# Later turn slots for the streamed modulation sums, with a separate latest slot for up and down stages and a four-deep ada_sums buffer

A Trainium2 kernel in raw Bass, reviewed for correctness before it was run.

## The reference

~~~python
import jax, jax.numpy as jnp
from jax import lax
import numpy as np
D_MODEL = 1024
BATCH = 1
SEQ = 256
DEPTH = 2
GRID_W = 64
CTX_LEN = 256
EPS = 1e-6
D_FF = 2816
LRU_WIDTH = 512
LRU_HEADS = 8
LRU_HEAD_DIM = LRU_WIDTH // LRU_HEADS
CONV_WIDTH = 4
CONV_LEFT = 2
RG_C = 8.0
MLP_GROUPS = 4
MLP_GROUP_DIM = 128
MLP_WIDTH = MLP_GROUPS * MLP_GROUP_DIM
CHUNK = 128
ROWS_PER_CHUNK = CHUNK // GRID_W
MIX_WIDTH = LRU_WIDTH + MLP_WIDTH
IN_PROJ_WIDTH = 2 * LRU_WIDTH + 2 * MLP_WIDTH
N_MOD = 9
kernel_name = "hybrid_rglru_chunkmlp_macaron_dit"
def rmsnorm(x, g):
    x32 = x.astype(jnp.float32)
    y = x32 * lax.rsqrt(jnp.mean(x32 * x32, axis=-1, keepdims=True) + EPS)
    return (y * g.astype(jnp.float32)).astype(x.dtype)
def layernorm(x, g):
    x32 = x.astype(jnp.float32)
    mu = jnp.mean(x32, axis=-1, keepdims=True)
    xc = x32 - mu
    y = xc * lax.rsqrt(jnp.mean(xc * xc, axis=-1, keepdims=True) + EPS)
    return (y * g.astype(jnp.float32)).astype(x.dtype)
def modulate(z, shift, scale):
    return z * (1.0 + scale) + shift
def swiglu(z, w_in, w_out):
    gate, up = jnp.split(z @ w_in, 2, axis=-1)
    return (jax.nn.silu(gate) * up) @ w_out
def short_conv(x, w, b):
    n = x.shape[1]
    xp = jnp.pad(x, ((0, 0), (CONV_LEFT, CONV_WIDTH - 1 - CONV_LEFT), (0, 0)))
    y = b
    for k in range(CONV_WIDTH):
        y = y + xp[:, k:k + n] * w[k]
    return y
def rglru_coeffs(xc, w_r, b_r, w_i, b_i, lam):
    bsz, n, _ = xc.shape
    xh = xc.reshape(bsz, n, LRU_HEADS, LRU_HEAD_DIM)
    r = jax.nn.sigmoid(jnp.einsum("bnhd,hde->bnhe", xh, w_r).reshape(bsz, n, LRU_WIDTH) + b_r)
    i = jax.nn.sigmoid(jnp.einsum("bnhd,hde->bnhe", xh, w_i).reshape(bsz, n, LRU_WIDTH) + b_i)
    log_a = (-RG_C * r * jax.nn.softplus(-lam)).astype(jnp.float32)
    a = jnp.exp(log_a)
    b = jnp.sqrt(-jnp.expm1(2.0 * log_a)) * (i * xc).astype(jnp.float32)
    return a, b
def _combine(left, right):
    a_l, b_l = left
    a_r, b_r = right
    return a_l * a_r, a_r * b_l + b_r
def linear_scan(a, b, h0, reverse):
    a_cum, h = lax.associative_scan(_combine, (a, b), reverse=reverse, axis=1)
    return h + a_cum * h0[:, None, :]
def lru_scans(xl, conv_w, conv_b, w_r, b_r, w_i, b_i, lam, h0_f, h0_b):
    xc = short_conv(xl, conv_w, conv_b)
    a_f, b_f = rglru_coeffs(xc, w_r[0], b_r[0], w_i[0], b_i[0], lam[0])
    h_f = linear_scan(a_f, b_f, h0_f, reverse=False)
    a_b, b_b = rglru_coeffs(xc, w_r[1], b_r[1], w_i[1], b_i[1], lam[1])
    h_b = linear_scan(a_b, b_b, h0_b, reverse=True)
    return h_f, h_b
def spatial_gating(u, v, norm_g, w_s, b_s, n_chunks):
    bsz = v.shape[0]
    v = layernorm(v, norm_g)
    vc = v.reshape(bsz, n_chunks, CHUNK, MLP_GROUPS, MLP_GROUP_DIM)
    z = jnp.einsum("gpq,bnqgc->bnpgc", w_s, vc) + b_s.T[None, None, :, :, None]
    return u * z.reshape(u.shape)
def mix_out(p, h_f, h_b, sgu_norm_g, sgu_w, sgu_b, w_out, n_chunks):
    gl = p[..., LRU_WIDTH:2 * LRU_WIDTH]
    u = p[..., 2 * LRU_WIDTH:2 * LRU_WIDTH + MLP_WIDTH]
    v = p[..., 2 * LRU_WIDTH + MLP_WIDTH:]
    y_lru = (h_f + h_b).astype(p.dtype) * jax.nn.gelu(gl)
    y_sgu = spatial_gating(u, v, sgu_norm_g, sgu_w, sgu_b, n_chunks)
    return jnp.concatenate([y_lru, y_sgu], axis=-1) @ w_out
def setup_inputs(seed: int = 0) -> dict:
    key = jax.random.key(seed)
    ks = jax.random.split(key, 32)
    f32 = jnp.float32
    def nrm(k, shape, s):
        return jax.random.normal(k, shape, f32) * s
    def gain(k, shape):
        return 1.0 + 0.02 * jax.random.normal(k, shape, f32)
    u = jax.random.uniform(ks[20], (DEPTH, 2, LRU_WIDTH), f32, minval=0.9, maxval=0.999)
    a0 = u ** (1.0 / RG_C)
    lru_lambda = jnp.log(a0) - jnp.log1p(-a0)
    return {
        "x": nrm(ks[0], (BATCH, SEQ, D_MODEL), 1.0),
        "c": nrm(ks[1], (BATCH, D_MODEL), 1.0),
        "ctx": nrm(ks[2], (BATCH, CTX_LEN, D_MODEL), 1.0),
        "c_ctx": nrm(ks[3], (D_MODEL,), 1.0),
        "w_ada": nrm(ks[4], (DEPTH, D_MODEL, N_MOD * D_MODEL), 0.5 * D_MODEL ** -0.5),
        "b_ada": nrm(ks[5], (DEPTH, N_MOD * D_MODEL), 0.02),
        "ffn1_norm_g": gain(ks[6], (DEPTH, D_MODEL)),
        "ffn1_w_in": nrm(ks[7], (DEPTH, D_MODEL, 2 * D_FF), D_MODEL ** -0.5),
        "ffn1_w_out": nrm(ks[8], (DEPTH, D_FF, D_MODEL), D_FF ** -0.5),
        "mix_norm_g": gain(ks[9], (DEPTH, D_MODEL)),
        "w_in_mix": nrm(ks[10], (DEPTH, D_MODEL, IN_PROJ_WIDTH), D_MODEL ** -0.5),
        "lru_conv_w": nrm(ks[11], (DEPTH, CONV_WIDTH, LRU_WIDTH), CONV_WIDTH ** -0.5),
        "lru_conv_b": nrm(ks[12], (DEPTH, LRU_WIDTH), 0.02),
        "lru_w_r": nrm(ks[13], (DEPTH, 2, LRU_HEADS, LRU_HEAD_DIM, LRU_HEAD_DIM), LRU_HEAD_DIM ** -0.5),
        "lru_b_r": nrm(ks[14], (DEPTH, 2, LRU_WIDTH), 0.02),
        "lru_w_i": nrm(ks[15], (DEPTH, 2, LRU_HEADS, LRU_HEAD_DIM, LRU_HEAD_DIM), LRU_HEAD_DIM ** -0.5),
        "lru_b_i": nrm(ks[16], (DEPTH, 2, LRU_WIDTH), 0.02),
        "lru_lambda": lru_lambda,
        "sgu_norm_g": gain(ks[17], (DEPTH, MLP_WIDTH)),
        "sgu_w": nrm(ks[18], (DEPTH, MLP_GROUPS, CHUNK, CHUNK), CHUNK ** -0.5),
        "sgu_b": nrm(ks[19], (DEPTH, MLP_GROUPS, CHUNK), 0.02),
        "w_out_mix": nrm(ks[21], (DEPTH, MIX_WIDTH, D_MODEL), MIX_WIDTH ** -0.5),
        "ffn2_norm_g": gain(ks[22], (DEPTH, D_MODEL)),
        "ffn2_w_in": nrm(ks[23], (DEPTH, D_MODEL, 2 * D_FF), D_MODEL ** -0.5),
        "ffn2_w_out": nrm(ks[24], (DEPTH, D_FF, D_MODEL), D_FF ** -0.5),
        "final_norm_g": gain(ks[25], (D_MODEL,)),
    }
def reference(x, c, ctx, c_ctx, w_ada, b_ada, ffn1_norm_g, ffn1_w_in, ffn1_w_out,
              mix_norm_g, w_in_mix, lru_conv_w, lru_conv_b, lru_w_r, lru_b_r, lru_w_i,
              lru_b_i, lru_lambda, sgu_norm_g, sgu_w, sgu_b, w_out_mix,
              ffn2_norm_g, ffn2_w_in, ffn2_w_out, final_norm_g):
    bsz, n_lat, _ = x.shape
    rows = n_lat // GRID_W
    n_chunks_lat = rows // ROWS_PER_CHUNK
    n_chunks_ctx = CTX_LEN // CHUNK
    zeros_state = jnp.zeros((bsz, LRU_WIDTH), jnp.float32)
    sc = jax.nn.silu(c)
    scc = jax.nn.silu(c_ctx)[None, :]
    h, hc = x, ctx
    for l in range(DEPTH):
        last = l == DEPTH - 1
        m = jnp.split((sc @ w_ada[l] + b_ada[l])[:, None, :], N_MOD, axis=-1)
        mc = jnp.split((scc @ w_ada[l] + b_ada[l])[:, None, :], N_MOD, axis=-1)
        h = h + 0.5 * m[2] * swiglu(modulate(rmsnorm(h, ffn1_norm_g[l]), m[0], m[1]),
                                    ffn1_w_in[l], ffn1_w_out[l])
        hc = hc + 0.5 * mc[2] * swiglu(modulate(rmsnorm(hc, ffn1_norm_g[l]), mc[0], mc[1]),
                                       ffn1_w_in[l], ffn1_w_out[l])
        lru_p = (lru_conv_w[l], lru_conv_b[l], lru_w_r[l], lru_b_r[l],
                 lru_w_i[l], lru_b_i[l], lru_lambda[l])
        zc = modulate(rmsnorm(hc, mix_norm_g[l]), mc[3], mc[4])
        if not last:
            pc = zc @ w_in_mix[l]
            hf_c, hb_c = lru_scans(pc[..., :LRU_WIDTH], *lru_p, zeros_state, zeros_state)
            hc = hc + mc[5] * mix_out(pc, hf_c, hb_c, sgu_norm_g[l], sgu_w[l], sgu_b[l],
                                      w_out_mix[l], n_chunks_ctx)
        else:
            hf_c, hb_c = lru_scans(zc @ w_in_mix[l][:, :LRU_WIDTH], *lru_p,
                                   zeros_state, zeros_state)
        z = modulate(rmsnorm(h, mix_norm_g[l]), m[3], m[4])
        p = z @ w_in_mix[l]
        hf, hb = lru_scans(p[..., :LRU_WIDTH], *lru_p, hf_c[:, -1], hb_c[:, 0])
        h = h + m[5] * mix_out(p, hf, hb, sgu_norm_g[l], sgu_w[l], sgu_b[l],
                               w_out_mix[l], n_chunks_lat)
        h = h + 0.5 * m[8] * swiglu(modulate(rmsnorm(h, ffn2_norm_g[l]), m[6], m[7]),
                                    ffn2_w_in[l], ffn2_w_out[l])
        if not last:
            hc = hc + 0.5 * mc[8] * swiglu(modulate(rmsnorm(hc, ffn2_norm_g[l]), mc[6], mc[7]),
                                           ffn2_w_in[l], ffn2_w_out[l])
    return rmsnorm(h, final_norm_g)
_drawn_inputs = setup_inputs
def setup_inputs(seed=0):
    import zlib
    import numpy as np
    out = dict(_drawn_inputs(seed))
    spreads = {}
    factors = {'ffn1_norm_g': 8.0,
     'mix_norm_g': 3.915,
     'lru_b_r': 37.353,
     'lru_b_i': 32.555,
     'sgu_norm_g': 8.0,
     'sgu_b': 8.0,
     'ffn2_norm_g': 8.0,
     'final_norm_g': 7.949,
     'lru_conv_b': 3.174}
    for name, (base, spread) in spreads.items():
        noise = np.random.default_rng([zlib.crc32(name.encode()), seed]).standard_normal(out[name].shape)
        drawn = base * np.exp(spread * noise) if base else spread * noise
        out[name] = __import__('jax').numpy.asarray(drawn.astype(out[name].dtype))
    for name, factor in factors.items():
        out[name] = (out[name] * factor).astype(out[name].dtype)
    return out
~~~

## The kernel before

This version passed the check below.

Parts that the change does not touch are left out, as marked.

~~~python
from contextlib import ExitStack
import numpy as np
import concourse.bass as bass
from concourse import mybir
F32 = mybir.dt.float32
F32R = mybir.dt.float32r
ACT = mybir.ActivationFunctionType
ALU = mybir.AluOpType
AX_X = mybir.AxisListType.X
P = 128
D = 1024
KD = D // P
SEQ = 256
T = 512
DFF = 2816
KF = DFF // P
DEPTH = 2
LT = 4
NMOD = 9
EPS = 1e-6
RING = 4
SLOT = 8 * P
UP_SLOTS = 2 * KF
DOWN_SLOTS = 24
IN_SLOTS = 16
OUT_SLOTS = 8
LAYER_SLOTS = 2 * (UP_SLOTS + DOWN_SLOTS) + IN_SLOTS + OUT_SLOTS
SLOTS = DEPTH * LAYER_SLOTS
ADA_ORDER = [(0, 2), (0, 3), (0, 4), (0, 5), (0, 6), (0, 7), (0, 8), (1, 0), (1, 1), (1, 2),
             (1, 3), (1, 4), (1, 5), (1, 6), (1, 7), (1, 8)]
assert sorted(ADA_ORDER) == [(l, m) for l in range(DEPTH) for m in range(NMOD)][2:]
UP_MODS = {(0, 0): 4, (0, 1): 3, (1, 0): 3, (1, 1): 0}
DOWN_MODS = {(0, 0): 2, (0, 1): 2, (1, 0): 2, (1, 1): 0}
RING_FROM = 4
TURN_LAG = 10
TURN_BY = UP_SLOTS - 7
FOLD_AT = (1, 4)
GATE_LAG = 3
GATE_HIGH_AT = (1, 2, 5, 7)
GATE_LOW_AT = (0, 1, 5, 7)
SIDE = 3
SWEEP_LAG = 2
X_PIECES = 4
WARM_UP = 2
SUMS_DIRECT = 2
ADA_RING = 2
OUT_PIECES = (slice(0, 1), slice(1, 3), slice(3, 6))
OUT_LAST = slice(6, 8)
LAT0 = 112
Y_ORDER = [(0, 1, 2, 3, 4, 5, 6, 7), (0, 1, 2, 4, 5, 6, 7, 3)]
C_CVEC = 0
C_BADA = C_CVEC + KD * 2
C_GAIN = C_BADA + DEPTH * NMOD * KD
C_CONV = C_GAIN + (DEPTH * 3 + 1) * KD
C_BR = C_CONV + DEPTH * 5 * LT
C_BI = C_BR + DEPTH * 2 * LT
C_LAM = C_BI + DEPTH * 2 * LT
C_SGU = C_LAM + DEPTH * 2 * LT
N_PAR = C_SGU + DEPTH * LT
def schedule():
    at, slot, mod, ffn, tile = {}, 0, 0, 0, 0
    for l in range(DEPTH):
        for i, part in enumerate(("ffn0", "mix", "ffn1")):
            n = 3 * l + i
            at["norm", n] = dict(mod=mod)
            if part == "mix":
                at[l, "in"] = dict(slot=slot)
                slot += IN_SLOTS
                at[l, "out"] = dict(slot=slot, tile=tile)
                slot += OUT_SLOTS
            else:
                f = int(part[3])
                at[l, "up", f] = dict(slot=slot, mod=mod, ffn=ffn, mods=UP_MODS[l, f], first=RING_FROM)
                slot += UP_SLOTS
                mod += UP_MODS[l, f]
                at[l, "down", f] = dict(slot=slot, mod=mod, ffn=ffn, tile=tile, mods=DOWN_MODS[l, f], first=0)
                slot += DOWN_SLOTS
                mod += DOWN_MODS[l, f]
                ffn += 1
            tile += KD
    assert slot == SLOTS and mod == len(ADA_ORDER)
    return at
AT = schedule()
def build(nc, x_t, params, head_w, ada_w, weights, gate_w, sgu_w, sgu_b, out):
    with ExitStack() as ctx:
        def sb(name, shape, dt=F32, scope=ctx):
            return scope.enter_context(nc.sbuf_tensor(name, shape, dt))
        def sem(name):
            return ctx.enter_context(nc.semaphore(name))
        res = sb("res", [P, KD, T])
        with ExitStack() as down_scope:
            down_acc = [sb(f"down_acc{i}", [P, 2, D], F32, down_scope) for i in range(2)]
        with ExitStack() as end_scope:
            final = sb("final", [P, KD, SEQ], F32, end_scope)
        z_hi = sb("z_hi", [P, KD, T], F32R)
        z_lo = sb("z_lo", [P, KD, T], F32R)
        raw = sb("raw", [P, RING, SLOT])
        w_hi = sb("w_hi", [P, RING, SLOT], F32R)
        w_lo = sb("w_lo", [P, RING, SLOT], F32R)
        ada_raw = sb("ada_raw", [P, ADA_RING, D])
        bd = ada_raw.rearrange("p r (b c) -> p (r b) c", c=P)
        ada_turned = sb("ada_turned", [P, 2 * KD, 32])
        ada_sums = sb("ada_sums", [P, 2, 2 * KD])
        scr = sb("scr", [P, 3, T])
        mods = sb("mods", [P, DEPTH * NMOD * KD, 2])
        n_gain = sb("n_gain", [P, DEPTH * 3, KD, 2])
        n_shift = sb("n_shift", [P, DEPTH * 3, KD, 2])
        gates = sb("gates", [P, DEPTH * 3, KD, 2])
        par = sb("par", [P, N_PAR])
        c_cols = sb("c_cols", [P, KD, 32])
        ident = sb("ident", [P, P])
        ones = sb("ones", [P, P])
        lam_t = sb("lam_t", [P, 6, DEPTH * 2 * LT])
        half_b = sb("half_b", [P, 2, DEPTH * 2 * LT])
        tok = sb("tok", [P, 4])
        tokr = sb("tokr", [P, 4])
        mhalf = sb("mhalf", [P, 8])
        eps = mhalf[:, 4:5]
        bn6 = sb("bn6", [P, 4, 6])
        bn2 = sb("bn2", [P, 4, 2])
        warm = sb("warm", [P, 1])
        base_gain = sb("base_gain", [P, KD])
        with ExitStack() as head_scope:
            ada_head = sb("ada_head", [P, KD, KD * 2 * P], F32, head_scope)
            head_sq = sb("head_sq", [P, KD, T], F32, head_scope)
        with ExitStack() as up_scope:
            sb("up_h_hi", [P, KF - 4, T], F32, up_scope)
            up_acc = [sb("up_acc0", [P, 2, D], F32, up_scope)]
            sb("up_h_lo", [P, KF - 4, T], F32, up_scope)
            up_acc.append(sb("up_acc1", [P, 2, D], F32, up_scope))
        with ExitStack() as ffn_scope:
            h_hi = sb("h_hi", [P, KF, T], F32R, ffn_scope)
            h_lo = sb("h_lo", [P, KF, T], F32R, ffn_scope)
        with ExitStack() as y_scope:
            y_hi = sb("y_hi", [P, KD, T], F32R, y_scope)
            y_lo = sb("y_lo", [P, KD, T], F32R, y_scope)
        with ExitStack() as y_scope:
            sb("y_before", [P, 34 * T - 16], F32, y_scope)
            y_hi_alone = sb("y_hi_alone", [P, KD, SEQ], F32R, y_scope)
            y_lo_alone = sb("y_lo_alone", [P, KD, SEQ], F32R, y_scope)
        def over(name):
            with ExitStack() as scope:
                return sb(name, [P, SLOT], F32R, scope)
        ahead_hi, ahead_lo = [None] * 3, [None] * 3
        ahead_hi[1] = over("w_hi_row5")
        l_s = sb("l_s", [P, 4, T])
        ahead_lo[1] = over("w_lo_row5")
        l_q = sb("l_q", [P, 4, T])
        ahead_hi[2] = over("w_hi_row6")
        l_bx = sb("l_bx", [P, 4, T])
        ahead_lo[2] = over("w_lo_row6")
        l_a = sb("l_a", [P, 4, T])
        with ExitStack() as gate_scope:
            sb("y_lru_first", [P, 2, T], F32, gate_scope)
# ... lines 155 to 173 left out
        bank = [ctx.enter_context(nc.psum_tensor(f"bank{i}", [P, 512], F32)) for i in range(8)]
# ... lines 175 to 184 left out
        halves_folded, quarters_folded = sem("halves_folded"), sem("quarters_folded")
        turned, summed, mods_ready = sem("turned"), sem("summed"), sem("mods_ready")
        head_in = [sem(f"head_in{i}") for i in range(KD)]
        head_sum, head_mm, head_turned = sem("head_sum"), sem("head_mm"), sem("head_turned")
        x_in = [sem(f"x_in{i}") for i in range(X_PIECES)]
        par_in, out_done, mix_in, bd_in = sem("par_in"), sem("out_done"), sem("mix_in"), sem("bd_in")
        const_ready, cvec_ready = sem("const_ready"), sem("cvec_ready")
        prepped, pool_chain, dve_chain, act_chain = sem("prepped"), sem("pool_chain"), sem("dve_chain"), sem("act_chain")
        silu_ready, hid_ready = sem("silu_ready"), sem("hid_ready")
        hid_hi_ready, hid_lo_ready = sem("hid_hi_ready"), sem("hid_lo_ready")
        res_ready, sq_ready, sqsum_ready = sem("res_ready"), sem("sq_ready"), sem("sqsum_ready")
        lat_done, res_lat_ready, sq_lat_ready = sem("lat_done"), sem("res_lat_ready"), sem("sq_lat_ready")
        total_ready = sem("total_ready")
        ss_done, var_ready, rstd_ready = sem("ss_done"), sem("var_ready"), sem("rstd_ready")
        bcast_done = sem("bcast_done")
        gain_ready, base_gain_ready = sem("gain_ready"), sem("base_gain_ready")
        inverse_ready, again_done = sem("inverse_ready"), sem("again_done")
        final_ready, final_last_ready = sem("final_ready"), sem("final_last_ready")
        zt_ready, z_hi_ready, z_ready = sem("zt_ready"), sem("z_hi_ready"), sem("z_ready")
        copy_ready, xc_ready, gate_mm = sem("copy_ready"), sem("xc_ready"), sem("gate_mm")
        split_hi_ready, split_lo_ready = sem("split_hi_ready"), sem("split_lo_ready")
        ti_ready, exp_ready = sem("ti_ready"), sem("exp_ready")
        sqrt_ready, scan_ready = sem("sqrt_ready"), sem("scan_ready")
        gelu_ready, vvar_ready, vrstd_ready = sem("gelu_ready"), sem("vvar_ready"), sem("vrstd_ready")
        vn_ready, spatial_mm, zz_ready = sem("vn_ready"), sem("spatial_mm"), sem("zz_ready")
        y_ready, y_hi_ready, y_lo_ready = sem("y_ready"), sem("y_hi_ready"), sem("y_lo_ready")
        lam_ready, bd_zero, pad_zero = sem("lam_ready"), sem("bd_zero"), sem("pad_zero")
        block = ctx.enter_context(nc.Block())
        COLS = (slice(0, SEQ), slice(SEQ, T))
        LATENT, CONTEXT, BOTH = (COLS[0], COLS[0]), (COLS[1], COLS[1]), (slice(0, T), slice(0, T))
        ALONE = (COLS[0], slice(LAT0, LAT0 + SEQ))
        def all_of(n_streams):
            return BOTH if n_streams == 2 else ALONE
        def y_of(l):
            return (y_hi_alone, y_lo_alone, COLS[0]) if l == DEPTH - 1 else (y_hi, y_lo, slice(0, T))
        def y_count(l, k):
            return KD * l + Y_ORDER[l].index(k) + 1
        def row_cols(n, s):
            return COLS[s] if streams(dft(n)) == 2 else ALONE[1]
        HID0 = 2
        MODS0 = 1
        HID_LO0 = 1
        def dft(n):
            return SEQ if n >= 5 else T
        def gate_banks(l, u):
            return pa[2:4] if l == DEPTH - 1 and u % 2 else [p_ada, p_misc]
        def streams(width):
            return 1 if width == SEQ else 2
        def halves(n):
            return sum(streams(dft(i)) for i in range(n))
        def ring_piece(at, t):
            m, k = divmod(t - at["first"], KD)
            return (at["mod"] + m, k) if 0 <= m < at["mods"] else None
        def turn_of(at, t):
            for m in range(at["mods"]):
                if t == min(at["first"] + KD * m + TURN_LAG, TURN_BY):
                    return at["mod"] + m
            return None
        def acc_count(mod, k, st):
            return mod * 2 * (KD - 1) + (k - 1) * 2 + st + 1
        def quarter(g):
            first = (g % 2) * D + (g // 2) * 512
            return slice(first, first + 512)
        def acc_of(at, mod):
            return (down_acc if at["first"] == 0 else up_acc)[(mod - at["mod"]) % 2]
        def pieces(n):
            both = range(streams(dft(n)))
            return [(k, s) for k in range(KD) for s in both] if n == 0 else [(k, s) for s in both for k in range(KD)]
        def z_piece(n, k, s):
            return KD * halves(n) + pieces(n).index((k, s)) + 1
        def split_rows(n):
            return () if n == 0 or streams(dft(n)) == 1 else (6, 7) if n % 3 == 2 else (7,)
        def split_before(n):
            return sum(len(split_rows(i)) for i in range(n))
        def pool_sums(n):
            return sum(6 if len(split_rows(i)) < 2 else 5 for i in range(1, n + 1))
        def tail_bank(d, s, n):
            if n % 3 == 2 and d < 2:
                return (p_ada, p_misc)[d]
            if n == 3 * DEPTH - 1 and d in (4, 5):
                return pa[d - 4]
            return po[d % 2] if s == 0 or d not in split_rows(n) else pa[3] if d == KD - 1 else p_ada
        @block.sync
        def _(sp):
            def slot_dma(s, r):
                if isinstance(s, int) and s >= SLOTS:
                    return
                if not isinstance(s, int) or s >= RING:
                    sp.wait_ge(lo_ready, s - (RING - 1))
                src = weights[s] if isinstance(s, int) else weights[bass.ds(s, 1)].rearrange("a p n -> p (a n)")
                sp.dma_start(raw[:, r, :], src).then_inc(raw_in[r], 16)
            def piece_dma(at, t):
                row = ring_piece(at, t)
                if row is None:
                    return
                mod, k = row
                u = mod * KD + k
                if u >= ADA_RING:
                    m, kk = divmod(u - ADA_RING, KD)
                    if kk == 0:
                        sp.wait_ge(acc_first, 2 * m + 2)
                    else:
                        sp.wait_ge(acc_done, acc_count(m, kk, 1))
                sp.dma_start(ada_raw[:, u % ADA_RING, :], ada_w[u]).then_inc(ada_in[u % ADA_RING], 16)
            def stage(base):
                def body(i):
                    for q in range(4):
# ... lines 292 to 303 left out
            for k in range(KD):
                sp.dma_start(ada_head[:, k, :], head_w[k]).then_inc(head_in[k], 16)
                if k in (0, 1, 2, 7):
                    q = min(k, RING - 1)
                    slot_dma(q, q)
            for s in range(RING, 8):
                slot_dma(s, s % RING)
            for l in range(DEPTH):
                for f in range(2):
                    up, down = AT[l, "up", f], AT[l, "down", f]
                    if l == DEPTH - 1 and f == 1:
                        run(stage(up["slot"]), UP_SLOTS // 4, 0)
                        run(stage(down["slot"]), DOWN_SLOTS // 4, 2)
                        continue
                    for t in range(UP_SLOTS):
                        piece_dma(up, t + ADA_RING)
                        piece_dma(down, t + ADA_RING - UP_SLOTS)
                        slot_dma(up["slot"] + 8 + t, t % RING)
                    for t in range(DOWN_SLOTS):
                        piece_dma(down, t + ADA_RING)
                        slot_dma(down["slot"] + 8 + t, t % RING)
# ... lines 325 to 328 left out
                    if f == 0:
                        sp.wait_ge(slot_done, down["slot"] + DOWN_SLOTS)
                        sp.dma_start(ws[:], sgu_w[l]).then_inc(mix_in, 16)
                        sp.dma_start(bs[:], sgu_b[l].partition_broadcast(P)).then_inc(mix_in, 16)
# ... lines 333 to 348 left out
        def _(pe):
            def product(bank, blk, r, x_hi, x_lo, k, part, start, stop, ahead=None):
# ... lines 351 to 356 left out
                return m
            def sums(dst, src, s, start, stop):
                for j in range(2):
                    m = 2 * s + j
                    mm = pe.matmul(dst[:, j:j + 1], scr[:, src, m * P:(m + 1) * P], ones[:, 0:1],
                                   start=start and j == 0, stop=stop, skip_group_check=True)
                return mm
# ... lines 364 to 492 left out
            def up_stage(l, f):
# ... lines 494 to 509 left out
                if at["mods"]:
                    for t in range(4, UP_SLOTS):
                        slot(t // 4, t % 4)
                else:
                    with pe.Fori(1, UP_SLOTS // 4) as i:
                        for p in range(4):
                            slot(i, p)
# ... lines 517 to 712 left out
        def _(act):
# ... lines 714 to 752 left out
                                   bias=n_shift[:, n, k, s:s + 1]).then_inc(z_hi_ready, 1)
                if not split_rows(n):
                    for k, s in pieces(n):
                        z_high(k, s)
                        if n == 3 * DEPTH - 1 and k == 4:
                            split_hi(base + 3, 3)
                        if n == 0 and s == 1:
                            for q in {0: (1,), 1: (2,), 6: (3,)}.get(k, ()):
                                split_hi(q, q)
                        if n == 0 and s == 1 and k == 4:
                            act.wait_ge(lam_ready, 1)
                            act.activation(lam_t[:, 1, :], lam_t[:, 0, :], ACT.Exp, scale=-1.0).then_inc(lam_ready, 1)
                    act.activation(warm[:], ones[:, 0:1], ACT.Silu)
                    return
                def weight(q):
                    act.wait_ge(slot_done, base - 3 + q)
                    split_hi(base + q, q)
                for d in split_rows(n):
                    square_half(d, n, 0)
                if split_rows(n)[0] == 7:
                    weight(1)
                    z_high(0, 0)
                    z_high(1, 0)
                    weight(2)
                    z_high(2, 0)
                    z_high(3, 0)
                    square_half(7, n, 1)
                else:
                    weight(2)
                    square_half(6, n, 1)
                    for k in range(4):
                        z_high(k, 0)
                    square_half(7, n, 1)
                for k in range(4, KD):
                    z_high(k, 0)
                weight(3)
                for k in range(KD):
                    z_high(k, 1)
            def ring_acts(at, t):
                row = ring_piece(at, t)
                if row is not None and row[1] == 0:
                    mod = row[0]
                    act.wait_ge(ada_in[0], 16 * (mod * KD // ADA_RING + 1))
                    if mod >= 2:
                        act.wait_ge(turned, 4 * (mod - 1))
                    for st in range(2):
                        act.activation(acc_of(at, mod)[:, st, :], ada_raw[:, 0, :], ACT.Copy,
                                       scale=c_cols[:, 0, st:st + 1]).then_inc(acc_first, 1)
                mod = turn_of(at, t - 1)
                if mod is not None:
                    act.wait_ge(summed, mod + 1)
                    src = ada_sums[:, mod % 2, :].rearrange("p (b j) -> p b j", j=4)
                    for g in range(4):
                        rows = slice(mod * KD + 4 * (g // 2), mod * KD + 4 * (g // 2) + 4)
                        for j in range(4):
                            act.activation(mods[32 * j:32 * j + 32, rows, g % 2], src[32 * g:32 * g + 32, :, j],
                                           ACT.Copy).then_inc(mods_ready, 1)
            def up_stage(l, f):
                at = AT[l, "up", f]
                w = dft(3 * l + 2 * f)
                for t in range(UP_SLOTS):
                    q, jj = t % 4, t // 2
                    j = at["ffn"] * KF + jj
                    act.wait_ge(slot_done, at["slot"] + t + 1)
                    split_hi(at["slot"] + t + 4, q)
                    if q % 2 == 0:
                        act.activation(scr[:, q // 2, 0:w], pa[q][:, 0:w], ACT.Silu).then_inc(silu_ready, 1)
                    else:
                        act.wait_ge(hid_ready, HID0 + 1 + j)
                        act.activation(h_hi[:, jj, all_of(streams(w))[1]], scr[:, 2, 0:w], ACT.Copy).then_inc(hid_hi_ready, 1)
                    ring_acts(at, t)
            def down_stage(l, f):
                at = AT[l, "down", f]
                n = 3 * l + 2 * f + 1
                for q in range(DOWN_SLOTS - (3 if split_rows(n) else 0)):
                    act.wait_ge(slot_done, at["slot"] + q + 1)
                    if q == DOWN_SLOTS - 1:
                        square(KD - 1, n)
                    split_hi(at["slot"] + q + 4, q % 4)
                    if q % 3 == 2 and q < DOWN_SLOTS - 1:
                        square(q // 3, n)
                    if n == 3 * DEPTH and q == 5:
                        act.activation(warm[:], ones[:, 0:1], ACT.Sqrt)
                    if q % 3 == 2 and n == 3 * DEPTH:
                        act.wait_ge(sq_ready, KD * n + q // 3 + 1)
                        by_gain(q // 3)
                    ring_acts(at, q)
                norm(n, at["slot"] + DOWN_SLOTS)
            def gate_hi(t):
                if t >= 2:
                    act.wait_ge(gate_mm, 2 * (t - 1))
                act.wait_ge(xc_ready, t + 1)
                act.activation(xc_high[:, t % 2, :], xc[:, t, :], ACT.Copy).then_inc(split_hi_ready, 1)
            def weight_ahead(slot, i):
                act.wait_ge(raw_in[i], 16 * (slot // RING + 1))
                if i > 0:
                    act.wait_ge(scan_ready, 4 * (DEPTH - 1) + 3)
                act.activation(ahead_hi[i][:], raw[:, i, :], ACT.Copy).then_inc(hi_ready, 1)
            def in_stage(l):
                at = AT[l, "in"]
                wl = SEQ if l == DEPTH - 1 else T
                ns = wl // SEQ
                if l == 0:
# ... lines 856 to 859 left out
                for q in range(IN_SLOTS):
# ... lines 861 to 914 left out
                    for k in rows.get(q, ()):
# ... lines 916 to 919 left out
                        act.wait_ge(y_ready, y_count(l, k))
                        src = y_lru if k < 4 else y_sgu
                        high, _, cols = y_of(l)
                        act.activation(high[:, k, cols], src[:, k % 4, 0:wl], ACT.Copy).then_inc(y_hi_ready, 1)
            def out_stage(l):
                at = AT[l, "out"]
# ... lines 926 to 940 left out
                    square(7, n)
                    root(n)
                    split_hi(after + 2, 2)
                    act.wait_ge(slot_done, after)
                    norm(n, after)
                    return
                for q in range(OUT_SLOTS - len(split_rows(n))):
                    act.wait_ge(slot_done, at["slot"] + q + 1)
                    if q == OUT_SLOTS - 1:
                        square(q, n)
                    split_hi(at["slot"] + q + 4, q % 4)
                    if q < OUT_SLOTS - 1:
                        square(q, n)
                norm(n, at["slot"] + OUT_SLOTS)
            act.wait_ge(const_ready, 1)
            act.activation(warm[:], ones[:, 0:1], ACT.Silu)
            for d in range(KD):
                if d * X_PIECES % KD == 0:
                    act.wait_ge(x_in[d * X_PIECES // KD], 16)
                square(d, 0)
            act.wait_ge(par_in, 16)
            act.activation(c_cols[:, :, 0:2], par[:, C_CVEC:C_CVEC + 2 * KD].rearrange("p (k s) -> p k s", s=2),
                           ACT.Silu).then_inc(cvec_ready, 1)
            split_hi(0, 0)
            norm(0, 0)
            for l in range(DEPTH):
                up_stage(l, 0)
                down_stage(l, 0)
                in_stage(l)
                out_stage(l)
                up_stage(l, 1)
                down_stage(l, 1)
        @block.vector
        def _(dve):
            chain = [0]
            def link(ins):
                chain[0] += 1
                ins.then_inc(dve_chain, 1)
                dve.wait_ge(dve_chain, chain[0])
            def split_lo(s, r):
                if isinstance(s, int) and s >= SLOTS:
                    return
                dve.wait_ge(hi_ready, s + 1)
                dve.tensor_tensor(w_lo[:, r, :], raw[:, r, :], w_hi[:, r, :].bitcast(F32), ALU.subtract).then_inc(lo_ready, 1)
            def ada_turn(at, mod):
                acc = acc_of(at, mod).rearrange("p s n -> p (s n)")
                dve.wait_ge(quarters_folded, 64 * (mod + 1))
                for g in range(4):
                    own = slice(32 * g, 32 * g + 32)
                    dve.transpose(ada_turned[own, :, :].rearrange("p b r -> p (b r)"), acc[own, quarter(g)]).then_inc(turned, 1)
                dve.wait_ge(turned, 4 * (mod + 1))
                if mod >= 2:
                    dve.wait_ge(mods_ready, MODS0 + 16 * (mod - 1))
                dve.tensor_reduce(ada_sums[:, mod % 2, :], ada_turned[:], AX_X, ALU.add).then_inc(summed, 1)
            def residual(n, d, s, ready):
                if d == 0 and s == 0:
                    dve.wait_ge(prepped, 2 * n - 1)
                m = dve.scalar_tensor_tensor(res[:, d, COLS[s]], tail_bank(d, s, n)[:, COLS[s]], gates[:, n - 1, d, s:s + 1],
                                             res[:, d, COLS[s]], ALU.mult, ALU.add)
                if ready is not None:
                    m.then_inc(ready, 1)
            def add_square(n, d):
                w = dft(n)
                dve.wait_ge(sq_ready, KD * n + d + 1)
                if d > 1:
                    dve.wait_ge(sqsum_ready, pool_sums(n - 1) + d - 1)
                dve.tensor_tensor(scr[:, 2, 0:w], scr[:, 2, 0:w], scr[:, d % 2, 0:w], ALU.add).then_inc(sqsum_ready, 1)
            def residual_row(n, d):
                both = streams(dft(n)) == 2
                residual(n, d, 0, None if both else res_ready)
                if both:
                    residual(n, d, 1, res_ready)
            def norm(n, base):
                w = dft(n)
                if n == 0:
                    first = SUMS_DIRECT
                    for d in range(first + 1, KD):
                        dve.wait_ge(sq_ready, d + 1)
                        if d > first + 1:
                            dve.wait_ge(head_sum, d - first - 1)
                        dve.tensor_tensor(scr[:, 2, :], head_sq[:, first, :] if d == first + 1 else scr[:, 2, :], head_sq[:, d, :],
                                          ALU.add).then_inc(head_sum, 1)
                def variance(s):
                    dve.wait_ge(ss_done, halves(n) + s + 1)
                    dve.tensor_scalar(tok[:, 2 * s:2 * s + 2], ss_bank(n, s)[:, 0:2], 1.0 / D, EPS,
                                      ALU.mult, ALU.add).then_inc(var_ready, 1)
                def total(s):
                    rows = split_rows(n)
                    dve.wait_ge(sqsum_ready, pool_sums(n))
                    for i, d in enumerate(rows):
                        dve.wait_ge(sq_ready if s else sq_lat_ready, KD * n + d + 1 if s else split_before(n) + i + 1)
                        m = dve.tensor_tensor(scr[:, 2, COLS[s]], scr[:, 2, COLS[s]], scr[:, d % 2, COLS[s]], ALU.add)
                        if d == rows[-1]:
                            m.then_inc(total_ready, 1)
                        else:
                            link(m)
                for i, d in enumerate(split_rows(n)):
                    dve.wait_ge(lat_done, split_before(n) + i + 1)
                    residual(n, d, 0, res_lat_ready)
                if split_rows(n):
                    total(0)
                if n >= 3 * DEPTH - 1:
                    dve.wait_ge(var_ready, halves(n) + 1)
                    dve.reciprocal(tokr[:, 0:2], tok[:, 0:2]).then_inc(rstd_ready, 1)
                else:
# ... lines 1046 to 1075 left out
                def head_turn(b):
                    dve.wait_ge(head_mm, b + 1)
                    dve.transpose(ada_turned[:, 0:2, :].rearrange("p b r -> p (b r)"),
                                  (p_ada, p_misc)[b % 2][:, 0:64]).then_inc(head_turned, 1)
                    dve.wait_ge(head_turned, b + 1)
                    if b == 0:
                        dve.wait_ge(base_gain_ready, 1)
                    dve.tensor_tensor(n_shift[:, 0, b, :], ada_turned[:, 0, 0:2], par[:, C_BADA + b:C_BADA + b + 1].to_broadcast([P, 2]),
                                      ALU.add)
                    m = dve.scalar_tensor_tensor(n_gain[:, 0, b, :], ada_turned[:, 1, 0:2], par[:, C_GAIN + b:C_GAIN + b + 1],
                                                 base_gain[:, b:b + 1].to_broadcast([P, 2]), ALU.mult, ALU.add)
                    if b == KD - 1:
                        m.then_inc(mods_ready, MODS0)
                        dve.wait_ge(mods_ready, MODS0)
                    else:
                        link(m)
                if n == 0:
                    for k in range(KD):
# ... lines 1094 to 1098 left out
                        if k in (0, 1, 2, 7):
                            q = min(k, RING - 1)
                            split_lo(q, q)
                        if k == 2:
# ... lines 1103 to 1144 left out
            def up_stage(l, f):
                at = AT[l, "up", f]
                w = dft(3 * l + 2 * f)
                def slot(i, p):
# ... lines 1149 to 1158 left out
                    if q % 2 == 1:
                        dve.wait_ge(hid_hi_ready, j + 1)
                        hid = slice(jj, jj + 1) if isinstance(jj, int) else bass.ds(jj, 1)
                        dve.tensor_tensor(h_lo[:, hid, all_of(streams(w))[1]].rearrange("p a n -> p (a n)"), scr[:, 2, 0:w],
                                          h_hi[:, hid, all_of(streams(w))[1]].rearrange("p a n -> p (a n)").bitcast(F32),
                                          ALU.subtract).then_inc(hid_lo_ready, 1)
                for t in range(UP_SLOTS):
                    ring_turn(at, t)
                    ring_adds(at, t)
# ... lines 1168 to 1170 left out
            def down_stage(l, f):
                at = AT[l, "down", f]
                n = 3 * l + 2 * f + 1
                for q in range(DOWN_SLOTS - (3 if split_rows(n) else 0)):
                    ring_turn(at, q)
                    ring_adds(at, q)
                    dve.wait_ge(slot_done, at["slot"] + q + 1)
                    if q % 3 == 2:
                        residual_row(n, q // 3)
                    if q < DOWN_SLOTS - 1:
                        split_lo(at["slot"] + q + 4, q % 4)
                norm(n, at["slot"] + DOWN_SLOTS)
            def conv(l, t):
                dve.wait_ge(copy_ready, 8 * l + t + 1)
# ... lines 1185 to 1222 left out
            def spatial_gate(l, g, wl):
                m4 = wl // P
                dve.wait_ge(spatial_mm, 4 * l + g + 1)
                src = (p_ada, p_misc, po[0], po[1])[g][:, 0:wl].rearrange("p (m j) -> p m j", j=P)
                o = y_sgu[:, g, 0:wl].rearrange("p (m j) -> p m j", j=P)
                c = C_SGU + l * LT + g
                if g == 0:
                    dve.wait_ge(mix_in, 32 * (l + 1))
                dve.scalar_tensor_tensor(o, src, par[:, c:c + 1], bs[:, g, :].unsqueeze(1).to_broadcast([P, m4, P]),
                                         ALU.mult, ALU.add).then_inc(zz_ready, 1)
            def y_full(l, k, wl):
# ... lines 1234 to 1241 left out
            def y_low(l, k, wl):
                src = y_lru if k < 4 else y_sgu
                high, low, cols = y_of(l)
                dve.wait_ge(y_hi_ready, y_count(l, k))
                dve.tensor_tensor(low[:, k, cols], src[:, k % 4, 0:wl], high[:, k, cols].bitcast(F32),
                                  ALU.subtract).then_inc(y_lo_ready, 1)
            def weight_ahead(slot, i):
# ... lines 1249 to 1401 left out
        def _(pool):
# ... lines 1403 to 1410 left out
            def prep_norm(l, i):
                n = 3 * l + i
                at = [ADA_ORDER.index((l, 3 * i + j)) for j in range(2)]
                pool.wait_ge(mods_ready, MODS0 + 16 * (max(at) + 1))
                a, b = at[0] * KD, at[1] * KD
                pool.tensor_tensor(n_shift[:, n, :, :], mods[:, a:a + KD, :], bias_of(l, 3 * i), ALU.add)
# ... lines 1417 to 1421 left out
            def prep_gate(l, i):
                n = 3 * l + i
                at = ADA_ORDER.index((l, 3 * i + 2))
                pool.wait_ge(mods_ready, MODS0 + 16 * (at + 1))
                a = at * KD
                link(pool.tensor_tensor(gates[:, n, :, :], mods[:, a:a + KD, :], bias_of(l, 3 * i + 2), ALU.add))
# ... lines 1428 to 1510 left out
def _weight_stream(w_in, w_out, w_in_mix, w_out_mix):
# ... lines 1512 to 1515 left out
    for f in range(2):
        up = w_in[f].reshape(KD, P, 2, KF, P).transpose(3, 2, 1, 0, 4).reshape(UP_SLOTS, P, SLOT)
        down = np.zeros((KD, P, 24, P), w_out[f].dtype)
        down[:, :, :KF] = w_out[f].reshape(KF, P, KD, P).transpose(2, 1, 0, 3)
        down = down.reshape(KD, P, 3, SLOT).transpose(0, 2, 1, 3).reshape(DOWN_SLOTS, P, SLOT)
        parts += [up, down]
        if f == 0:
# ... lines 1523 to 1530 left out
def kernel(**inputs):
# ... lines 1532 to 1555 left out
    args = [nc.dram_tensor(k, v.shape, F32, kind="ExternalInput").ap() for k, v in arrays.items()]
    out = nc.dram_tensor("out", (P, KD, SEQ), F32, kind="ExternalOutput").ap()
# ... lines 1558 to 1561 left out
~~~

## The change

The streamed modulation vectors are accumulated, folded by quarters, transposed on the Vector engine and copied into `mods` by the Scalar engine, alongside the FFN weight slots. The change moves the turns up to three slots later, so that the folds have landed by the time the Vector engine asks for them and it does not stall. `TURN_BY` becomes a limit per stage kind, which keeps the last turn of an up stage or a down stage inside that stage's loop. `ada_sums` grows from two to four rows, so a reduction waits only for the copy-out of the module four places earlier.

~~~diff
--- before.py
+++ after.py
@@ -31,10 +31,10 @@
 assert sorted(ADA_ORDER) == [(l, m) for l in range(DEPTH) for m in range(NMOD)][2:]
 UP_MODS = {(0, 0): 4, (0, 1): 3, (1, 0): 3, (1, 1): 0}
 DOWN_MODS = {(0, 0): 2, (0, 1): 2, (1, 0): 2, (1, 1): 0}
 RING_FROM = 4
-TURN_LAG = 10
-TURN_BY = UP_SLOTS - 7
+TURN_LAG = 13
+TURN_BY = {UP_SLOTS: UP_SLOTS - 7, DOWN_SLOTS: DOWN_SLOTS - 4}
 FOLD_AT = (1, 4)
 GATE_LAG = 3
 GATE_HIGH_AT = (1, 2, 5, 7)
 GATE_LOW_AT = (0, 1, 5, 7)
@@ -99,9 +99,9 @@
         w_lo = sb("w_lo", [P, RING, SLOT], F32R)
         ada_raw = sb("ada_raw", [P, ADA_RING, D])
         bd = ada_raw.rearrange("p r (b c) -> p (r b) c", c=P)
         ada_turned = sb("ada_turned", [P, 2 * KD, 32])
-        ada_sums = sb("ada_sums", [P, 2, 2 * KD])
+        ada_sums = sb("ada_sums", [P, 4, 2 * KD])
         scr = sb("scr", [P, 3, T])
         mods = sb("mods", [P, DEPTH * NMOD * KD, 2])
         n_gain = sb("n_gain", [P, DEPTH * 3, KD, 2])
         n_shift = sb("n_shift", [P, DEPTH * 3, KD, 2])
@@ -236,9 +236,9 @@
             m, k = divmod(t - at["first"], KD)
             return (at["mod"] + m, k) if 0 <= m < at["mods"] else None
         def turn_of(at, t):
             for m in range(at["mods"]):
-                if t == min(at["first"] + KD * m + TURN_LAG, TURN_BY):
+                if t == min(at["first"] + KD * m + TURN_LAG, TURN_BY[DOWN_SLOTS if at["first"] == 0 else UP_SLOTS]):
                     return at["mod"] + m
             return None
         def acc_count(mod, k, st):
             return mod * 2 * (KD - 1) + (k - 1) * 2 + st + 1
@@ -800,9 +800,9 @@
                                        scale=c_cols[:, 0, st:st + 1]).then_inc(acc_first, 1)
                 mod = turn_of(at, t - 1)
                 if mod is not None:
                     act.wait_ge(summed, mod + 1)
-                    src = ada_sums[:, mod % 2, :].rearrange("p (b j) -> p b j", j=4)
+                    src = ada_sums[:, mod % 4, :].rearrange("p (b j) -> p b j", j=4)
                     for g in range(4):
                         rows = slice(mod * KD + 4 * (g // 2), mod * KD + 4 * (g // 2) + 4)
                         for j in range(4):
                             act.activation(mods[32 * j:32 * j + 32, rows, g % 2], src[32 * g:32 * g + 32, :, j],
@@ -988,11 +988,11 @@
                 for g in range(4):
                     own = slice(32 * g, 32 * g + 32)
                     dve.transpose(ada_turned[own, :, :].rearrange("p b r -> p (b r)"), acc[own, quarter(g)]).then_inc(turned, 1)
                 dve.wait_ge(turned, 4 * (mod + 1))
-                if mod >= 2:
-                    dve.wait_ge(mods_ready, MODS0 + 16 * (mod - 1))
-                dve.tensor_reduce(ada_sums[:, mod % 2, :], ada_turned[:], AX_X, ALU.add).then_inc(summed, 1)
+                if mod >= 4:
+                    dve.wait_ge(mods_ready, MODS0 + 16 * (mod - 3))
+                dve.tensor_reduce(ada_sums[:, mod % 4, :], ada_turned[:], AX_X, ALU.add).then_inc(summed, 1)
             def residual(n, d, s, ready):
                 if d == 0 and s == 0:
                     dve.wait_ge(prepped, 2 * n - 1)
                 m = dve.scalar_tensor_tensor(res[:, d, COLS[s]], tail_bank(d, s, n)[:, COLS[s]], gates[:, n - 1, d, s:s + 1],
~~~

## The check

The check is the build for the chip, then a run in the instruction-level simulator with its race detector on. The run must end, and the outputs must be finite and agree with the reference within bounds. The ways it can end:

A. it passes
B. a data race: two accesses to the same memory (SBUF, PSUM or DRAM) that nothing orders, a PSUM bank conflict among them
C. a semaphore race: a wait that different increments can meet, or an increment or clear that is not ordered with a wait and can change what the wait sees
D. deadlock or hang: instructions wait on each other for ever, whether the build finds the cycle, the simulator stops, or the run times out
E. NaN or inf turns up in an output or on the way
F. wrong values: finite, but they differ from the reference by more than the check allows
G. a read of memory that was never written or still holds another tile's data, or an access out of bounds
H. the build refuses the kernel: no space, an operand or instruction that the hardware rules do not allow, or a check of the builder such as low-precision accumulation
I. the chip stops the program with an error

## The review, before the run

**Turn slots, worked out.** With `KD = 8`, `UP_SLOTS = 44` and `DOWN_SLOTS = 24`:
- Up stages (`first = 4`) turned at 14, 22, 30, 37. They now turn at 17, 25, 33, min(41, 37) = 37.
- Down stages (`first = 0`) turned at 10 and 18. They now turn at 13 and min(21, 20) = 20.

**ada_sums.** DVE writes row `mod % 4` and ACT reads the same row. The guard `MODS0 + 16 * (mod - 3)` is exactly the count once module `mod - 4` has made its 16 copies. This is safe.

**Accumulator reuse.** ACT's first write for module m+2 is at `first + 8m + 16` and waits `turned >= 4 * (mod - 1)`. The turn is now at `first + 8m + 13`, still three slots earlier. There is no cycle.

**up_acc over h_hi and h_lo.** `up_acc0` lies on `h_hi` rows 18 to 21, and `up_acc1` on the same rows of `h_lo`. Row 18 is written at t = 37.
- The last `up_acc0` turn is at 33, and ACT waits for its `summed` at t = 34, before writing `h_hi` row 18.
- For the four-module stage, the `up_acc1` turn at 37 precedes the `h_lo` write in DVE's own slot order, and it waits on `turned`.

Both are safe.

**down_acc over z_hi.** The next norm overwrites `z_hi`. The DVE turn at q = 20 comes before DVE's norm work, and it waits on `turned`. ACT's `z_high` depends on that norm work, so the order most likely survives.

**Space.** `ada_sums` grows by 128 bytes per partition. The visible persistent buffers take about 121 KB and the h region 90,112 bytes. That is close to 211.4 KB against the roughly 208 KiB (212,992 bytes) that the Trainium skill's SBUF page calls usable. It fits by the visible tensors. The scoped aliases opened after `ada_sums` all shift together.

**ACT copy-out in down stages: the least trusted place.** DVE turns at slot t, but ACT copies one slot later: `mod = turn_of(at, t - 1)`. Both engines run `for q in range(DOWN_SLOTS - (3 if split_rows(n) else 0))`. Every down stage that carries modules has n = 1, 3 or 4, where `split_rows(n)` is `(7,)`. The loops therefore run q = 0 to 20.
- DVE reaches `ring_turn(at, 20)` and performs the second turn.
- ACT would need `ring_acts(at, 21)`, which never runs. At q = 20 it evaluates `turn_of(at, 19)`, which is None.
- Before the change the turn was at 18 and the copy at 19, both inside the loop.

The next stage does not recover the module, because `turn_of` returns only modules of its own `at`. `norm(n, base)` receives no `at`, and its visible body has no copy-out.

The lost modules are 5, 10 and 15. The first is `ADA_ORDER[5] = (0, 7)`, the FFN2 scale of layer 0. `prep_norm(0, 2)` on Pool waits `mods_ready >= MODS0 + 16 * (5 + 1) = 97`. Modules 0 to 4 and the head give 1 + 80 = 81.

The next increments belong to module 6, at t = 18 of `up_stage(0, 1)`. That stage needs z from norm 2, which needs the gain and shift that Pool is waiting to prepare. Pool waits on ACT, ACT waits on PE's slots, PE waits on z, and z waits on Pool. No other increment of `mods_ready` is visible.

**Which symptom comes first.** `mods` rows for module 5 stay unwritten, but Pool's wait stands in front of the read. An uninitialised read or wrong values therefore cannot come before the stall. No new semaphore ambiguity appears, since the counts only fall short.

Chances: A 4%, B 2%, C 1%, D 89%, E 0.5%, F 1%, G 1%, H 1%, I 0.5%.

Forecast: D

## The result

The version deadlocked.

~~~text
DeadlockException: Deadlock detected!
simulate(): machine quiescent with 20 timeline(s) still parked — deadlock:
  core 0 I-12260: parked on SemWait { wait: SyncWait { sync_type: semaphore, id: 106, ant_name: Some("hi_ready"), wait_mode: sem_ge_imm, wait_value: Some(83), wait_reg: None }, receive_overhead_ns: 7 }
  core 0 I-12262: parked on DeviceAcquire { device: Engine { engine: DVE, component: WAIT_STAGE }, role: OTHER, parts: DeviceParts { mask: 65535, mode: 0 } }
  core 0 I-12265: parked on DeviceAcquire { device: Engine { engine: DVE, component: WAIT_STAGE }, role: OTHER, parts: DeviceParts { mask: 65535, mode: 0 } }
  core 0 I-14504: parked on SemWait { wait: SyncWait { sync_type: semaphore, id: 115, ant_name: Some("mods_ready"), wait_mode: sem_ge_imm, wait_value: Some(97), wait_reg: None }, receive_overhead_ns: 35 }
  core 0 I-14505: parked on DeviceAcquire { device: Engine { engine: Pool, component: WAIT_STAGE }, role: OTHER, parts: DeviceParts { mask: 65535, mode: 0 } }
  core 0 I-14507: parked on DeviceAcquire { device: Engine { engine: Pool, component: WAIT_STAGE }, role: OTHER, parts: DeviceParts { mask: 65535, mode: 0 } }
  core 0 I-14509: parked on DeviceAcquire { device: Engine { engine: Pool, component: WAIT_STAGE }, role: OTHER, parts: DeviceParts { mask: 65535, mode: 0 } }
  core 0 I-14511: parked on DeviceAcquire { device: Engine { engine: Pool, component: WAIT_STAGE }, role: OTHER, parts: DeviceParts { mask: 65535, mode: 0 } }
  core 0 I-14513: parked on DeviceAcquire { device: Engine { engine: Pool, component: WAIT_STAGE }, role: OTHER, parts: DeviceParts { mask: 65535, mode: 0 } }
  core 0 I-14515: parked on DeviceAcquire { device: Engine { engine: Pool, component: WAIT_STAGE }, role: OTHER, parts: DeviceParts { mask: 65535, mode: 0 } }
  core 0 I-14517: parked on DeviceAcquire { device: Engine { engine: Pool, component: WAIT_STAGE }, role: OTHER, parts: DeviceParts { mask: 65535, mode: 0 } }
  core 0 I-14519: parked on DeviceAcquire { device: Engine { engine: Pool, component: WAIT_STAGE }, role: OTHER, parts: DeviceParts { mask: 65535, mode: 0 } }
  core 0 I-14750: parked on SemWait { wait: SyncWait { sync_type: semaphore, id: 107, ant_name: Some("lo_ready"), wait_mode: sem_ge_reg, wait_value: None, wait_reg: Some("SP_tmp_340") }, receive_overhead_ns: 0 }
  core 0 I-3561: parked on SemWait { wait: SyncWait { sync_type: semaphore, id: 170, ant_name: Some("ti_ready"), wait_mode: sem_ge_imm, wait_value: Some(7), wait_reg: None }, receive_overhead_ns: 12 }
[cut]
~~~

## The repair

A later version passed the same check. Against the failing version:

~~~diff
--- before.py
+++ after.py
@@ -27,19 +27,19 @@
 LAYER_SLOTS = 2 * (UP_SLOTS + DOWN_SLOTS) + IN_SLOTS + OUT_SLOTS
 SLOTS = DEPTH * LAYER_SLOTS
 ADA_ORDER = [(0, 2), (0, 3), (0, 4), (0, 5), (0, 6), (0, 7), (0, 8), (1, 0), (1, 1), (1, 2),
              (1, 3), (1, 4), (1, 5), (1, 6), (1, 7), (1, 8)]
 assert sorted(ADA_ORDER) == [(l, m) for l in range(DEPTH) for m in range(NMOD)][2:]
 UP_MODS = {(0, 0): 4, (0, 1): 3, (1, 0): 3, (1, 1): 0}
 DOWN_MODS = {(0, 0): 2, (0, 1): 2, (1, 0): 2, (1, 1): 0}
 RING_FROM = 4
 TURN_LAG = 13
-TURN_BY = {UP_SLOTS: UP_SLOTS - 7, DOWN_SLOTS: DOWN_SLOTS - 4}
+TURN_BY = {UP_SLOTS: UP_SLOTS - 7, DOWN_SLOTS: DOWN_SLOTS - 5}
 FOLD_AT = (1, 4)
 GATE_LAG = 3
 GATE_HIGH_AT = (1, 2, 5, 7)
 GATE_LOW_AT = (0, 1, 5, 7)
 SIDE = 3
 SWEEP_LAG = 2
 X_PIECES = 4
 WARM_UP = 2
 SUMS_DIRECT = 2
~~~

## Why

**The fault.** In a down stage DVE turns a module at slot t and ACT copies it out at slot t + 1, because `ring_acts` asks `mod = turn_of(at, t - 1)`. The change moved the second turn of every down stage that carries modules to slot 20, which is the last trip of both loops. The copy-out then has no trip left.

**The arithmetic.** For a down stage `at["first"]` is 0, so module m = 1 turns at `min(0 + 8 + 13, 24 - 4)` = 20. Before the change it was `min(18, 37)` = 18, with the copy at 19.

Both engines run `for q in range(DOWN_SLOTS - (3 if split_rows(n) else 0))`. The down stages that carry modules have n = 1, 3 and 4. `split_rows` gives `(7,)` for each, so q runs from 0 to 20. ACT calls `ring_acts(at, 20)`, which looks for a turn at 19 and finds none. `ring_acts(at, 21)` is never called. The modules that lose their copies are 5, 10 and 15, and module 5 is the first.

**How the message comes about.** `prep_norm(0, 2)` on Pool needs modules 4 and 5, so it waits for 1 + 16 * 6 = 97. That is the printed `mods_ready` wait, with Pool instructions queued behind it. The head gives 1 and modules 0 to 4 give 80, so 81 is all there is.

In ACT's code order, `down_stage(0, 0)` comes first, then `in_stage(0)`, `out_stage(0)` and `up_stage(0, 1)`. The missing copies belonged to the first. The next visible increments, those of module 6, come in the last.

The wait `hi_ready` 83 is for slot 82. Layer 0's input projection owns slots 68 to 83. The down stage and its norm split only up to slot 71, so a wait for slot 82 belongs to the input projection. The machine therefore stopped inside layer 0's mix part. ACT had left the down stage and had not reached `up_stage(0, 1)`. Pool waits for increments whose place in ACT's program has gone by, and the others appear to starve behind Pool.

**The repair.** `DOWN_SLOTS: DOWN_SLOTS - 5` puts the turn at `min(21, 19)` = 19. ACT then copies at q = 20, the last trip. All three modules get their 16 increments, so this is a cure and not a silencing: the data reach `mods` again. `TURN_LAG = 13`, the up-stage limit of 37 and the four rows of `ada_sums` are unchanged in the passing version, so none of them is the fault by itself; the later lag matters here because it pushes the second down-stage turn onto the limit.

**Not settled.** The body of `ring_turn` is left out, so that DVE turns at `turn_of(at, t)` is read from its call. Most of the Pool program and of `in_stage` is left out, so the link from Pool's wait to the missing split of slot 82 cannot be traced. The stop in the mix part suggests that work needed there stands behind `prep_norm(0, 2)` on Pool. The engine parked on `ti_ready` 7 is not named, and only 14 of the 20 parked timelines are printed.

## On a chip

It would hang a chip too, since by the code the sixteen increments are never issued before the wait that needs them. The Trainium skill's page "Debugging Trainium Hangs" names unsatisfiable semaphore waits among the usual causes of a kernel hang; the run would be expected to end in an execution timeout (not run).

## The review in hindsight

The review was right in letter and cause. The deciding step was to set the ACT lag `mod = turn_of(at, t - 1)` against the shortened range: "ACT would need `ring_acts(at, 21)`, which never runs." It also gave the wait of 97 that the tool then printed.

One thing it did not foresee is where the machine stops. The chain "ACT waits on PE's slots, PE waits on z, and z waits on Pool" is a sound reason why module 6's increments cannot arrive, and it runs through the z of norm 2. The `hi_ready` wait of 83 places the actual stop earlier, in layer 0's input projection, which comes before `out_stage` and norm 2 in ACT's code order. The order of Pool's work is in lines left out, so the review could not have seen it. It did not say that an earlier wait might stop the machine first, which the code as printed leaves open.

## What to carry to other kernels

When one engine acts a fixed number of slots after another in an unrolled loop, and nothing after the second engine's loop does the work left over, the slot of the first engine can be at most the last trip of the second engine's loop minus that lag. Take the last trip from the actual `range`, including any term that shortens it, and not from the nominal stage length. After moving such a schedule, list every item and confirm that both halves fall inside the loop, then compare the total of increments with each wait that counts on them.
